# A change to a kernel

A Trainium2 kernel in Tile. Each change is traced through the code before it is run; then its result is given, and at the end why.

## The inputs

From the reference program:

~~~python
D_MODEL = 1024
BATCH = 1
SEQ = 256
DEPTH = 1
GRID_W = 64
CTX_LEN = 256
RET_HEADS = 8
RET_QK_DIM = 64
RET_V_DIM = 128
RET_QK_WIDTH = RET_HEADS * RET_QK_DIM
RET_V_WIDTH = RET_HEADS * RET_V_DIM
CHUNK = 128
ROPE_BASE = 10000.0
FOURIER_GROUPS = 4
FOURIER_GROUP_DIM = 128
FOURIER_WIDTH = FOURIER_GROUPS * FOURIER_GROUP_DIM
Q_OFF = 0
K_OFF = Q_OFF + RET_QK_WIDTH
V_OFF = K_OFF + RET_QK_WIDTH
G_OFF = V_OFF + RET_V_WIDTH
F_OFF = G_OFF + RET_V_WIDTH
IN_COLS = F_OFF + FOURIER_WIDTH
N_BRANCHES = 2
FFN_DIM = 2816
CONV_W = 3
N_MOD = 6
EPS = 1e-6
CHUNK_2 = 64
RMS_EPS = 1e-6
RW_HEADS = 8
RW_HEAD_DIM = 64
RW_WIDTH = RW_HEADS * RW_HEAD_DIM
RW_DECAY_LORA = 64
RW_AAA_LORA = 64
RW_GATE_LORA = 128
RW_GN_EPS = 64e-5
ML_HEADS = 4
ML_HEAD_DIM = 128
ML_WIDTH = ML_HEADS * ML_HEAD_DIM
ML_CONV = 4
ML_NORM_EPS = 1e-5
N_BRANCH = 2
PEER_HEADS = 8
PEER_KEYS = 128
PEER_EXPERTS = PEER_KEYS * PEER_KEYS
PEER_QDIM = 256
PEER_HALF = PEER_QDIM // 2
PEER_TOPK = 16
def setup_inputs(seed=0):
    out = dict(first_inputs(seed))
    for name, value in second_inputs(seed + 1).items():
        if name != "x":
            out[name + "_2"] = value
    return out
def setup_inputs(seed=0):
    import zlib
    import numpy as np
    out = dict(_drawn_inputs(seed))
    spreads = {}
    factors = {'b_mod': 2.731,
     'b_branch_gate': 36.556,
     'conv_b': 6.423,
     'norm1_g_2': 2.767,
     'rw_a0_2': 3.164,
     'rw_k_k_2': 64.0,
     'rw_k_a_2': 4.749,
     'rw_gn_w_2': 41.584,
     'rw_gn_b_2': 41.92,
     'ml_conv_q_b_2': 59.304,
     'ml_conv_k_b_2': 63.312,
     'ml_b_i_2': 64.0,
     'ml_norm_w_2': 39.84,
     'gate_b_2': 7.488,
     'norm2_g_2': 25.536,
     'final_g_2': 7.718}
    for name, (base, spread) in spreads.items():
        noise = np.random.default_rng([zlib.crc32(name.encode()), seed]).standard_normal(out[name].shape)
        drawn = base * np.exp(spread * noise) if base else spread * noise
        out[name] = __import__('jax').numpy.asarray(drawn.astype(out[name].dtype))
    for name, factor in factors.items():
        out[name] = (out[name] * factor).astype(out[name].dtype)
    return out
~~~

## The kernel

This version passes the check below. Parts that the changes do not touch are left out, as marked.

~~~python
import math
from contextlib import ExitStack
import numpy as np
import concourse.bass as bass
import concourse.tile as tile
from concourse import mybir
from concourse._compat import with_exitstack
F32 = mybir.dt.float32
F32R = mybir.dt.float32r
BF16 = mybir.dt.bfloat16
U32 = mybir.dt.uint32
AF = mybir.ActivationFunctionType
ALU = mybir.AluOpType
AX = mybir.AxisListType
PSUM = bass.MemoryType.PSUM
P = 128
T = 256
D = 1024
KT = D // P
NB = T // P
RH = 8
FFN = 2816
NUP = 11
TOPK = 16
PH = 8
NUPS = (11, 11, 11, 11)
EPS = 1e-6
def _blob(parts):
    cols, off, arrs = {}, 0, []
    for name, a in parts:
        a = np.asarray(a, np.float32)
        full = np.zeros((P, int(np.prod(a.shape[1:]))), np.float32)
        full[: a.shape[0]] = a.reshape(a.shape[0], -1)
        cols[name] = (off, a.shape)
        off += full.shape[1]
        arrs.append(full)
    return np.ascontiguousarray(np.concatenate(arrs, axis=1)), cols
def _consts1():
# ... lines 39 to 57 left out
    _DFT = np.ascontiguousarray(np.concatenate([dl[:P], dl[P:], dd], axis=1).astype(np.float32))
    c = np.arange(384)[None, :] - 128 - p[:, None]
    lk = p[:, None] + 128 * np.arange(2)[None, :]
    return [
        ("rot", rot), ("cos", cos), ("sin", sin),
        ("toepa", np.maximum(c, 0)), ("toepb", np.maximum(-c, 0)),
        ("ip1", np.tile(t + 1, (P, 1))), ("rev", np.tile(T - t, (P, 1))),
        ("wl", np.stack([255 - lk, lk], axis=1)),
    ]
def _consts2():
    p = np.arange(P)
    t = np.arange(T)
    same = (p[:, None] // 64) == (p[None, :] // 64)
# ... lines 71 to 88 left out
    return [
# ... lines 90 to 94 left out
        ("reset", np.tile((t % 64 != 0), (P, 1))),
        ("causal", p[:, None] <= p[None, :]),
    ]
def _cols(v):
    return np.asarray(v).reshape(-1, P).T
def _vec1(i):
    parts = [
        ("bmod", _cols(i["b_mod"][0])), ("n1w", _cols(i["norm1_w"][0])), ("n2w", _cols(i["norm2_w"][0])),
        ("fnw", _cols(i["final_norm_w"])), ("bbg", _cols(i["b_branch_gate"][0])),
        ("cw", np.stack([_cols(i["conv_w"][0, j]) for j in range(3)], axis=1)),
        ("cb", _cols(i["conv_b"][0])),
        ("dfp", _cols(np.repeat(i["ret_decay_f"][0], 64))), ("dbp", _cols(np.repeat(i["ret_decay_b"][0], 64))),
        ("dfr", np.broadcast_to(i["ret_decay_f"][0], (P, 8))), ("dbr", np.broadcast_to(i["ret_decay_b"][0], (P, 8))),
        ("cv", np.stack([_cols(i["c"][0]), _cols(i["c_ctx"])], axis=2)),
    ]
    return parts
def _vec2(i):
    g = lambda n: i[n + "_2"][0]
    parts = [
        ("n1g", _cols(g("norm1_g"))), ("mu", _cols(g("rw_mu"))), ("w0", _cols(g("rw_w0"))),
        ("a0", _cols(g("rw_a0"))), ("kk", _cols(g("rw_k_k"))), ("ka", _cols(g("rw_k_a"))),
        ("rk", _cols(g("rw_r_k").reshape(-1))), ("gnw", _cols(g("rw_gn_w"))), ("gnb", _cols(g("rw_gn_b"))),
        ("cqw", np.stack([_cols(g("ml_conv_q_w")[j]) for j in range(4)], axis=1)), ("cqb", _cols(g("ml_conv_q_b"))),
        ("ckw", np.stack([_cols(g("ml_conv_k_w")[j]) for j in range(4)], axis=1)), ("ckb", _cols(g("ml_conv_k_b"))),
        ("mnw", _cols(g("ml_norm_w"))), ("gb", _cols(g("gate_b"))), ("n2g", _cols(g("norm2_g"))),
        ("bi", g("ml_b_i").reshape(4, 1)), ("bf", g("ml_b_f").reshape(4, 1)),
    ]
    return parts
def _chunks(w, width=512):
    k, n = w.shape
    return np.ascontiguousarray(w.reshape(k // P, P, n // width, width).transpose(2, 1, 0, 3))
def _layout(i):
# ... lines 127 to 130 left out
    io = np.ascontiguousarray(np.stack([np.eye(P), np.ones((P, P)), np.ones((P, P)), np.tile(np.arange(P), (P, 1))], axis=1).astype(np.float32))
# ... lines 132 to 134 left out
                          for j in range(NUP)], axis=1)
    w2 = i["w_in_2"][0]
    a = {
        "xt": ft(i["x"][0]), "ct": ft(i["ctx"][0]),
        "vec1": v1, "con1": k1, "cv2": v2, "io": io, "dft": _DFT,
        "lora": np.ascontiguousarray(np.concatenate(
            [np.concatenate([i["rw_w_up_2"][0], i["rw_a_up_2"][0]], axis=0), i["rw_g_up_2"][0]], axis=1)),
        "wmod": _chunks(i["w_mod"][0]), "win": _chunks(i["w_in"][0]),
        "wro": _chunks(i["w_ret_out"][0]), "wfo": _chunks(i["w_four_out"][0]),
        "wbg": _chunks(i["w_branch_gate"][0]), "wo": _chunks(i["w_out"][0]),
        "wup": _chunks(wup),
        "wdn": np.ascontiguousarray(i["w_down"][0].reshape(NUP, 2, P, D).transpose(0, 2, 1, 3)),
        "wrw": _chunks(w2[:, :1536]), "wlo": _chunks(w2[:, 1536:1792], 256),
        "wml": _chunks(w2[:, 1792:3840]), "wif": _chunks(w2[:, 3840:3848], 8), "wg2": _chunks(w2[:, 3848:]),
        "prw": _chunks(i["p_rw_2"][0]), "pml": _chunks(i["p_ml_2"][0]), "wo2": _chunks(i["w_out_2"][0]),
        "wq": _chunks(i["peer_w_q_2"][0]),
        "skt": np.ascontiguousarray(i["peer_sub_keys_2"][0].reshape(16, P, P).transpose(2, 0, 1)),
        "put": np.ascontiguousarray(i["peer_u_2"][0].reshape(P, P, KT, P).transpose(0, 3, 2, 1)),
        "pv": np.ascontiguousarray(i["peer_v_2"][0].reshape(P, P, D)),
        "fg": np.ascontiguousarray(i["final_g_2"].reshape(1, D)),
    }
    return a, (v1c, k1c), v2c
class _Slots:
    def __init__(self, pool, classes):
        self.pool = pool
        self.classes = sorted(classes)
        self.free_ = {c: [f"s{c}_{i}" for i in range(n)] for c, n in classes}
        self.at = {}
    def __call__(self, shape, name, dt=F32):
        n = int(np.prod(shape[1:])) * 4
        c = next(c for c, _ in self.classes if c >= n)
        tag = self.free_[c].pop(0)
        t = self.pool.tile(shape, dt, tag=tag, name=name)
        self.at[name] = (c, tag)
        return t
    def free(self, *names):
        for n in names:
            c, tag = self.at.pop(n)
            self.free_[c].append(tag)
class _Builder:
    def __init__(self, tc, a, v1c, v2c, out, dbg):
        self.tc, self.nc, self.a, self.out, self.dbg = tc, tc.nc, a, out, dbg
        self.v1c, self.v2c = v1c, v2c
        self.beside = None
    def dump(self, name, ap):
        if self.dbg is not None and name in self.dbg:
            self.nc.sync.dma_start(self.dbg[name], ap)
    def ps(self, name, dt=F32):
        return self.pp.tile([P, 512], dt, tag="b", name=name, bufs=4)
    def psd(self, name):
        return self.pp.tile([P, 512], F32, tag="d", name=name, bufs=4)
    def tmp(self, shape, name, dt=F32):
        n = int(np.prod(shape[1:]))
        tag, bufs = next(x for x in (("t1", 6), ("t2", 4)) if int(x[0][1:]) * 256 >= n)
        return self.tp.tile(shape, dt, tag=tag, name=name, bufs=bufs)
    def split(self, src, h, l):
        self.nc.scalar.copy(h, src)
        self.nc.vector.tensor_sub(l, src, h.bitcast(F32))
    def weights(self, src, n=512, kts=2):
        nc = self.nc
        w = kts * n
        v = lambda t: t[:, :w].rearrange("p (k n) -> p k n", k=kts)
        wf = v(self.wp.tile([P, 1024], F32, tag="wf", name="wf", bufs=4))
        wh = v(self.wp.tile([P, 1024], F32R, tag="wh", name="wh", bufs=3))
        wl = v(self.wp.tile([P, 1024], F32R, tag="wl", name="wl", bufs=3))
        nc.sync.dma_start(wf, src)
        self.split(wf, wh, wl)
        return wh, wl
    def mm_b(self, ps, w, xs, k0, kts, c0, start, stop):
        nc, (xh, xl), (wh, wl) = self.nc, xs, w
        for k in range(kts):
            s, e = start and k == 0, stop and k == kts - 1
            p, q = wh[:, k, c0:c0 + P], wl[:, k, c0:c0 + P]
            nc.tensor.matmul(ps, p, xh[:, k0 + k, :], start=s, stop=False, skip_group_check=True)
            nc.tensor.matmul(ps, p, xl[:, k0 + k, :], start=False, stop=False, skip_group_check=True)
            nc.tensor.matmul(ps, q, xh[:, k0 + k, :], start=False, stop=e, skip_group_check=True)
    def mm_a(self, ps, w, xs, k0, kts, b, n, start, stop):
        nc, (xh, xl), (wh, wl) = self.nc, xs, w
        for k in range(kts):
            s, e = start and k == 0, stop and k == kts - 1
            x, y = xh[:, k0 + k, b * P:(b + 1) * P], xl[:, k0 + k, b * P:(b + 1) * P]
            nc.tensor.matmul(ps, x, wh[:, k, :n], start=s, stop=False)
            nc.tensor.matmul(ps, x, wl[:, k, :n], start=False, stop=False)
            nc.tensor.matmul(ps, y, wh[:, k, :n], start=False, stop=e)
    def lin(self, src, kts, n, bs=(), as_=()):
        pb = [[self.psd("psb").rearrange("p (a t) -> p a t", a=2) for _ in range(n // 256)] for _ in bs]
        pa = [[self.psd("psa") for _ in range(NB)] for _ in as_]
        st = min(1024 // n, kts)
        for k0 in range(0, kts, st):
            w = self.weights(src[:, k0:k0 + st], n, st)
            if self.beside is not None:
                self.beside()
            s, e = k0 == 0, k0 + st == kts
            for (x, _), pl in zip(bs, pb):
                for i in range(n // P):
                    self.mm_b(pl[i // 2][:, i % 2], w, x, k0, st, i * P, s and i % 2 == 0, e)
            for (x, _), pl in zip(as_, pa):
                for b in range(NB):
                    self.mm_a(pl[b][:, :n], w, x, k0, st, b, n, s, e)
        for (_, f), pl in zip(bs, pb):
            for i, ps in enumerate(pl):
                f(ps, 2 * i)
        for (_, f), pl in zip(as_, pa):
            for b, ps in enumerate(pl):
                f(ps[:, :n], b)
    def rstd(self, xt):
        nc = self.nc
        ps = self.psd("pss")
        for k in range(KT):
            sq = self.tmp([P, T], "sq")
            nc.scalar.activation(sq, xt[:, k], AF.Square)
            nc.tensor.matmul(ps[:, :T], self.ones, sq, start=k == 0, stop=k == KT - 1)
        r = self.tmp([P, T], "rstd")
        nc.scalar.activation(r, ps[:, :T], AF.Sqrt, bias=self.eps, scale=1.0 / D)
        nc.vector.reciprocal(r, r)
        return r
    def normed(self, xt, r, mul, add, name):
        nc, S = self.nc, self.S
        if name == "hx":
            h, l = (self.hp.tile([P, KT, T], F32R, tag=i, name=name + i) for i in "hl")
        else:
            h, l = (S([P, KT, T], name + i, F32R) for i in "hl")
        for k in range(KT):
            t = self.tmp([P, T], "nt")
            nc.vector.tensor_mul(t, xt[:, k], r)
            if add is None:
                nc.vector.tensor_scalar(t, t, mul[:, k:k + 1], None, op0=ALU.mult)
            else:
                nc.vector.tensor_scalar(t, t, mul[:, k:k + 1], add[:, k:k + 1], op0=ALU.mult, op1=ALU.add)
            self.split(t, h[:, k], l[:, k])
        return h, l
    def blob(self, src, cols, name, tag, width):
        t = self.cp.tile([P, width], F32, tag=tag, name=name)
        self.nc.sync.dma_start(t[:, :src.shape[1]], src)
        def get(n):
            o, shp = cols[n]
            w = int(np.prod(shp[1:]))
            ap = t[:shp[0], o:o + w]
            if len(shp) == 3:
                ap = ap.rearrange("p (a b) -> p a b", a=shp[1])
            return ap
        return get
    def block1(self, xt):
        nc, tc, a, S = self.nc, self.tc, self.a, self.S
        V = self.V1
        xct = S([P, KT, T], "xct")
        nc.sync.dma_start(xct, a["ct"])
        ident, ones = self.ident, self.ones
        cp = self.gp
        cs = cp.tile([P, KT, 2], F32, name="cs")
        nc.scalar.activation(cs, V("cv"), AF.Silu)
        mod = cp.tile([P, 48], F32, name="mod")
        modc = cp.tile([P, 16], F32, name="modc")
        def mod_load(j, k0):
            wf = self.wp.tile([P, 1024], F32, tag="wf", name="wf", bufs=4).rearrange("p (k n) -> p k n", k=2)
            nc.sync.dma_start(wf, a["wmod"][j][:, k0:k0 + 2])
            return wf
        def mod_pe(j):
            ps = self.ps("psm")
            for k0 in range(0, KT, 2):
                wf = mod_load(j, k0)
                for k in range(2):
                    nc.tensor.matmul(ps[:2], cs[:, k0 + k, :], wf[:, k, :], start=k0 + k == 0, stop=k0 + k == KT - 1)
            row = self.tmp([2, 512], "mrow")
            nc.scalar.copy(row, ps[:2])
            pt = self.ps("pst").rearrange("p (n c) -> p n c", c=2)
            for n in range(4):
                nc.tensor.transpose(pt[:, n, :], row[:, n * P:(n + 1) * P], ident[:2, :2])
            b = V("bmod")[:, 4 * j:4 * j + 4]
            nc.vector.tensor_add(mod[:, 4 * j:4 * j + 4], pt[:, :4, 0], b)
            nc.vector.tensor_add(modc[:, 4 * j:4 * j + 4], pt[:, :4, 1], b)
        def mod_dve(j):
            acc = self.tmp([P, 512], "macc")
            for k0 in range(0, KT, 2):
                wf = mod_load(j, k0)
                for k in range(2):
                    if k0 + k == 0:
                        nc.vector.tensor_scalar(acc, wf[:, k], cs[:, 0, 0:1], None, op0=ALU.mult)
                    else:
                        nc.vector.scalar_tensor_tensor(acc, wf[:, k], cs[:, k0 + k, 0:1], acc, op0=ALU.mult, op1=ALU.add)
            pt = self.ps("pst")
            for n in range(4):
                nc.tensor.matmul(pt[:, n:n + 1], acc[:, n * P:(n + 1) * P], ones[:, 0:1], start=True, stop=True)
            nc.vector.tensor_add(mod[:, 4 * j:4 * j + 4], pt[:, :4], V("bmod")[:, 4 * j:4 * j + 4])
        for j in range(4):
            mod_pe(j)
        self.C1 = C = self.blob(a["con1"], self.v1c[1], "con1", "blob", self.wid)
        m1 = cp.tile([P, 2, KT], F32, name="m1")
        nc.vector.scalar_tensor_tensor(m1[:, 0], mod[:, 8:16], 1.0, V("n1w"), op0=ALU.add, op1=ALU.mult)
        nc.vector.scalar_tensor_tensor(m1[:, 1], modc[:, 8:16], 1.0, V("n1w"), op0=ALU.add, op1=ALU.mult)
        r = self.rstd(xt)
        rc = self.rstd(xct)
        hx = self.normed(xt, r, m1[:, 0], mod[:, 0:8], "hx")
        hc = self.normed(xct, rc, m1[:, 1], modc[:, 0:8], "hc")
        S.free("xct")
        lgp = cp.tile([P, 2, 4], F32, name="lgp")
        lgr = cp.tile([P, 2, 8], F32, name="lgr")
        for i, (s, d) in enumerate((("dfp", "dfr"), ("dbp", "dbr"))):
            nc.scalar.activation(lgp[:, i], V(s), AF.Exp)
            nc.scalar.activation(lgr[:, i], V(d), AF.Exp)
        nc.vector.tensor_scalar(lgp, lgp, -1.0, None, op0=ALU.mult)
        nc.vector.tensor_scalar(lgr, lgr, -1.0, None, op0=ALU.mult)
        wl = C("wl")
        wctx = cp.tile([P, 2, 2, 8], F32, name="wctx")
        for i in range(2):
            for b in range(2):
                t = self.tmp([P, 8], "wct")
                nc.vector.tensor_scalar(t, lgr[:, i], wl[:, i, b:b + 1], None, op0=ALU.mult)
                nc.scalar.activation(wctx[:, i, b], t, AF.Exp)
        kt = S([P, 4, T], "kt")
        kw = S([P, 2, 2, 512], "kw")
        def rope(dst, scale):
            def consume(ps, n0):
                s = self.tmp([P, 2, T], "rs")
                nc.scalar.activation(s, ps, AF.Copy, scale=scale)
                pr = self.ps("psr").rearrange("p (a t) -> p a t", a=2)
                for i in range(2):
                    nc.tensor.matmul(pr[:, i], C("rot"), s[:, i], start=True, stop=True)
                u = self.tmp([P, 2, T], "ru")
                nc.vector.tensor_mul(u, pr, C("sin")[:, None, :].to_broadcast([P, 2, T]))
                d = dst[:, n0:n0 + 2]
                nc.vector.tensor_mul(d, s, C("cos")[:, None, :].to_broadcast([P, 2, T]))
                nc.vector.tensor_add(d, d, u)
            return consume
        def kctx(ps, b):
            ps = ps.rearrange("p (h d) -> p h d", h=8)
            for i in range(2):
                nc.vector.tensor_mul(kw[:, i, b].rearrange("p (h d) -> p h d", h=8), ps,
                                     wctx[:, i, b, :, None].to_broadcast([P, 8, 64]))
        self.lin(a["win"][1], KT, 512, bs=[(hx, rope(kt, 1.0))], as_=[(hc, kctx)])
        qt = S([P, 4, T], "qt")
        self.lin(a["win"][0], KT, 512, bs=[(hx, rope(qt, 0.125))])
        v = S([P, 2, D], "v")
        vc = S([P, 2, D], "vc")
        for j in range(2):
            def copy_to(dst, j=j):
                def f(ps, b):
                    nc.scalar.copy(dst[:, b, j * 512:(j + 1) * 512], ps)
                return f
            self.lin(a["win"][2 + j], KT, 512, as_=[(hc, copy_to(vc)), (hx, copy_to(v))])
        S.free("hch", "hcl")
        st = S([P, 2, 4, P], "st")
        for i in range(2):
            ps = self.ps("psst").rearrange("p (a e) -> p a e", a=4)
            for h in range(RH):
                for b in range(2):
                    nc.tensor.matmul(ps[64 * (h % 2):64 * (h % 2) + 64, h // 2, :], kw[:, i, b, h * 64:(h + 1) * 64],
                                     vc[:, b, h * P:(h + 1) * P], start=b == 0, stop=b == 1)
            nc.scalar.copy(st[:, i], ps)
        S.free("kw", "vc")
        self.dump("qt", qt)
        self.dump("kt", kt)
        self.dump("st", st)
        stat = cp.tile([P, 2, RH, 2], F32, name="stat")
        o = S([P, 2, D], "o")
        for h in range(RH):
            rows = slice(64 * (h % 2), 64 * (h % 2) + 64)
            if h % 2 == 0:
                qd = self.tmp([P, 2, T], "qd")
                for i, n in enumerate(("ip1", "rev")):
                    nc.scalar.activation(qd[:, i], C(n), AF.Exp, scale=lgp[:, i, h // 2:h // 2 + 1])
                    nc.vector.tensor_mul(qd[:, i], qd[:, i], qt[:, h // 2])
            e = self.tmp([P, 384], "toe")
            nc.vector.tensor_scalar(e, C("toepb"), lgr[:, 1, h:h + 1], None, op0=ALU.mult)
            nc.vector.scalar_tensor_tensor(e, C("toepa"), lgr[:, 0, h:h + 1], e, op0=ALU.mult, op1=ALU.add)
            nc.scalar.activation(e, e, AF.Exp)
            nc.vector.tensor_add(e[:, 128:256], e[:, 128:256], ident)
            ps = self.ps("pssc").rearrange("p (a t) -> p a t", a=2)
            pt = self.tmp([P, 2, T], "pt")
            for j in range(2):
                nc.tensor.matmul(ps[:, j], kt[rows, h // 2, j * P:(j + 1) * P], qt[rows, h // 2, :], start=True, stop=True)
                nc.vector.tensor_mul(pt[:, j], ps[:, j], e[:, 128:384] if j == 0 else e[:, 0:256])
            po = self.ps("pso")
            for b in range(2):
                q = po[:, b * P:(b + 1) * P]
                for j in range(2):
                    nc.tensor.matmul(q, pt[:, j, b * P:(b + 1) * P], v[:, j, h * P:(h + 1) * P], start=j == 0, stop=False)
                for i in range(2):
                    nc.tensor.matmul(q, qd[rows, i, b * P:(b + 1) * P], st[rows, i, h // 2, :], start=False, stop=i == 1)
            for b in range(2):
                bs = self.tmp([P, 6], "bs")
                nc.vector.bn_stats(bs, po[:, b * P:(b + 1) * P])
                nc.vector.bn_aggr(stat[:, b, h], bs)
            nc.scalar.copy(o[:, :, h * P:(h + 1) * P], po[:, :256].rearrange("p (b e) -> p b e", b=2))
        self.dump("o", o)
        gs = S([P, 2, D], "gs")
        for j in range(2):
            def silu(ps, b, j=j):
                nc.scalar.activation(gs[:, b, j * 512:(j + 1) * 512], ps, AF.Silu)
            self.lin(a["win"][4 + j], KT, 512, as_=[(hx, silu)])
            mod_dve(4 + j)
        f = S([P, 2, 512], "f")
        def fcopy(ps, b):
            nc.scalar.copy(f[:, b], ps)
        self.lin(a["win"][6], KT, 512, as_=[(hx, fcopy)])
        mod_dve(10)
        mod_dve(11)
        gr = S([P, KT, T], "gr")
        gf = S([P, KT, T], "gf")
        for j in range(4):
            def gates(ps, n0, j=j):
                for i in range(2):
                    n = 4 * j + n0 + i
                    nc.scalar.activation((gr if n < 8 else gf)[:, n % 8], ps[:, i], AF.Sigmoid, bias=V("bbg")[:, n:n + 1])
            self.lin(a["wbg"][j], KT, 512, bs=[(hx, gates)])
            mod_dve(6 + j)
        foh = S([P, 4, T], "foh", F32R)
        fol = S([P, 4, T], "fol", F32R)
        dl = self.wp.tile([P, 1024], F32, tag="wf", name="dl", bufs=4)
        nc.sync.dma_start(dl, a["dft"][:, :1024])
        dl = dl.rearrange("p (b t) -> p b t", b=2)
        dd = self.tmp([P, 256], "dd")
        nc.sync.dma_start(dd, a["dft"][:, 1024:])
        for g in range(4):
            ps = self.ps("psf")
            for b in range(2):
                nc.tensor.matmul(ps, f[:, b, g * P:(g + 1) * P], dl[:, b, :], start=b == 0, stop=b == 1)
            s = self.tmp([P, 2, T], "fs")
            nc.scalar.copy(s, ps.rearrange("p (a t) -> p a t", a=2))
            pz = self.ps("psz")
            for i in range(2):
                nc.tensor.matmul(pz[:, :T], dd[:, i * P:(i + 1) * P], s[:, i], start=i == 0, stop=i == 1)
            self.split(pz[:, :T], foh[:, g], fol[:, g])
        S.free("f")
        S.free("v", "kt", "qt", "st")
        rs = cp.tile([P, 2, RH], F32, name="rs8")
        nc.scalar.activation(rs, stat[:, :, :, 1], AF.Sqrt, bias=self.eps)
        nc.vector.reciprocal(rs, rs)
        for b in range(2):
            for h in range(RH):
                hs = slice(h * P, (h + 1) * P)
                nc.vector.tensor_scalar(o[:, b, hs], o[:, b, hs], stat[:, b, h, 0:1], rs[:, b, h:h + 1],
                                        op0=ALU.subtract, op1=ALU.mult)
            nc.vector.tensor_mul(o[:, b], o[:, b], gs[:, b])
        roh, rol = (self.hp.tile([P, KT, T], F32R, tag=i, name="ro" + i) for i in "hl")
        for b in range(2):
            for q in range(2):
                pt = self.ps("pstr").rearrange("p (a t) -> p a t", a=4)
                for i in range(4):
                    nc.tensor.transpose(pt[:, i], o[:, b, (4 * q + i) * P:(4 * q + i + 1) * P], ident)
                self.split(pt, roh[:, 4 * q:4 * q + 4, b * P:(b + 1) * P], rol[:, 4 * q:4 * q + 4, b * P:(b + 1) * P])
        S.free("gs", "o")
        mh, ml = self.merge(gr, gf, (a["wro"], KT, (roh, rol)), (a["wfo"], 4, (foh, fol)))
        S.free("foh", "fol", "gr", "gf")
        for j in range(2):
            def yout(ps, n0, j=j):
                for i in range(2):
                    n = 4 * j + n0 + i
                    nc.vector.scalar_tensor_tensor(xt[:, n], ps[:, i], mod[:, 16 + n:17 + n], xt[:, n], op0=ALU.mult, op1=ALU.add)
            self.lin(a["wo"][j], KT, 512, bs=[((mh, ml), yout)])
        S.free("mh", "ml")
        self.dump("x1", xt)
        m2 = cp.tile([P, KT], F32, name="m2")
        nc.vector.scalar_tensor_tensor(m2, mod[:, 32:40], 1.0, V("n2w"), op0=ALU.add, op1=ALU.mult)
        r = self.rstd(xt)
        h2 = self.normed(xt, r, m2, mod[:, 24:32], "hx")
        cw, cb = V("cw"), V("cb")
        acc = [self.ps("acc").rearrange("p (a t) -> p a t", a=2) for _ in range(4)]
        def down(j, fh, fl):
            for k in range(2):
                w = self.weights(a["wdn"][j][:, k:k + 1], D, 1)
                for n in range(8):
                    self.mm_b(acc[n // 2][:, n % 2], w, (fh[:, k:k + 1], fl[:, k:k + 1]), 0, 1, n * P,
                              j == 0 and k == 0 and n % 2 == 0, j == NUP - 1 and k == 1)
        late = None
        for j in range(NUP):
            act = {}
            def conv(ps, n0, j=j):
                cv = self.tmp([P, 2, T], "cv")
                for i in range(2):
                    n = (0 if n0 == 0 else 22) + 2 * j + i
                    nc.scalar.activation(cv[:, i], ps[:, i], AF.Identity, bias=cb[:, n:n + 1], scale=cw[:, 1, n:n + 1])
                    nc.vector.scalar_tensor_tensor(cv[:, i, 1:], ps[:, i, :T - 1], cw[:, 0, n:n + 1], cv[:, i, 1:], op0=ALU.mult, op1=ALU.add)
                    nc.vector.scalar_tensor_tensor(cv[:, i, :T - 1], ps[:, i, 1:], cw[:, 2, n:n + 1], cv[:, i, :T - 1], op0=ALU.mult, op1=ALU.add)
                act[n0] = cv
            self.lin(a["wup"][j], KT, 512, bs=[(h2, conv)])
            nc.scalar.activation(act[0], act[0], AF.Gelu_apprx_tanh)
            nc.vector.tensor_mul(act[0], act[0], act[2])
            fh = S([P, 2, T], "fh%d" % j, F32R)
            fl = S([P, 2, T], "fl%d" % j, F32R)
            self.split(act[0], fh, fl)
            if j:
                down(j - 1, *late)
                S.free("fh%d" % (j - 1), "fl%d" % (j - 1))
            late = (fh, fl)
        down(NUP - 1, *late)
        S.free("fh%d" % (NUP - 1), "fl%d" % (NUP - 1))
        for n in range(8):
            nc.vector.scalar_tensor_tensor(xt[:, n], acc[n // 2][:, n % 2], mod[:, 40 + n:41 + n], xt[:, n], op0=ALU.mult, op1=ALU.add)
        self.dump("mod", mod)
        self.dump("x2", xt)
        r = self.rstd(xt)
        for k in range(KT):
            nc.vector.tensor_mul(xt[:, k], xt[:, k], r)
            nc.vector.tensor_scalar(xt[:, k], xt[:, k], V("fnw")[:, k:k + 1], None, op0=ALU.mult)
        self.dump("x3", xt)
    def merge(self, gr, gf, one, two):
        nc, S = self.nc, self.S
        for j in range(2):
            def first(ps, n0, j=j):
                n = 4 * j + n0
                nc.vector.tensor_mul(gf[:, n:n + 2], ps, gf[:, n:n + 2])
            self.lin(two[0][j], two[1], 512, bs=[(two[2], first)])
        mh = S([P, KT, T], "mh", F32R)
        ml = S([P, KT, T], "ml", F32R)
        for j in range(2):
            def second(ps, n0, j=j):
                n = 4 * j + n0
                nc.vector.tensor_mul(gr[:, n:n + 2], ps, gr[:, n:n + 2])
                nc.vector.tensor_add(gr[:, n:n + 2], gr[:, n:n + 2], gf[:, n:n + 2])
                self.split(gr[:, n:n + 2], mh[:, n:n + 2], ml[:, n:n + 2])
            self.lin(one[0][j], one[1], 512, bs=[(one[2], second)])
        return mh, ml
    def block2(self, xt, C, V):
        nc, tc, a, S = self.nc, self.tc, self.a, self.S
        r = self.rstd(xt)
        hx = self.normed(xt, r, V("n1g"), None, "hx")
        pre = {}
        def early():
            for n in ("mq", "mk", "og"):
                pre[n] = S([P, 4, T], n)
            for n in ("gr", "gf"):
                pre[n] = S([P, KT, T], n)
        self.early, self.pre = early, pre
        rho, gc = self.ml_gates(hx, C, V)
        yr = self.rwkv(hx, C, V)
        ym = self.mlstm(hx, C, V, rho, gc)
        gr, gf = pre["gr"], pre["gf"]
        for j in range(4):
            def gates(ps, n0, j=j):
                for i in range(2):
                    n = 4 * j + n0 + i
                    nc.scalar.activation((gr if n < 8 else gf)[:, n % 8], ps[:, i], AF.Sigmoid, bias=V("gb")[:, n:n + 1])
            self.lin(a["wg2"][j], KT, 512, bs=[(hx, gates)])
        mh, ml = self.merge(gr, gf, (a["prw"], 4, yr), (a["pml"], 4, ym))
        S.free("yrh", "yrl", "ymh", "yml", "gr", "gf")
        for j in range(2):
            def yout(ps, n0, j=j):
                n = 4 * j + n0
                nc.vector.tensor_add(xt[:, n:n + 2], ps, xt[:, n:n + 2])
            self.lin(a["wo2"][j], KT, 512, bs=[((mh, ml), yout)])
        S.free("mh", "ml")
        self.dump("x4", xt)
    def rwkv(self, hx, C, V):
        nc, tc, a, S = self.nc, self.tc, self.a, self.S
        ident, rp = self.ident, self.gp
        omu = rp.tile([P, 14], F32, name="omu")
        nc.vector.tensor_scalar(omu, V("mu"), -1.0, 1.0, op0=ALU.mult, op1=ALU.add)
        def shift(dst, m0):
            def consume(ps, n0):
                for i in range(2):
                    d, m = dst[:, n0 + i], m0 + n0 + i
                    nc.scalar.activation(d, ps[:, i], AF.Copy, scale=omu[:, m:m + 1])
                    nc.vector.scalar_tensor_tensor(d[:, 1:], ps[:, i, :T - 1], V("mu")[:, m:m + 1], d[:, 1:], op0=ALU.mult, op1=ALU.add)
            return consume
        zl = self.tmp([P, 2, T], "zl")
        self.lin(a["wlo"][0], KT, 256, bs=[(hx, shift(zl, 12))])
        self.early()
        zk = S([P, 4, T], "zk")
        self.lin(a["wrw"][1], KT, 512, bs=[(hx, shift(zk, 4))])
        zr = S([P, 4, T], "zr")
        self.lin(a["wrw"][0], KT, 512, bs=[(hx, shift(zr, 0))])
        zv = S([P, 4, T], "zv")
        self.lin(a["wrw"][2], KT, 512, bs=[(hx, shift(zv, 8))])
        lora = self.wp.tile([P, 1024], F32, tag="wf", name="lora", bufs=4)
        nc.sync.dma_start(lora, a["lora"])
        nc.scalar.activation(zl[:64, 0], zl[:64, 0], AF.Tanh)
        nc.scalar.activation(zl[:, 1], zl[:, 1], AF.Sigmoid)
        lw = S([P, 4, T], "lw")
        at = S([P, 4, T], "at")
        gt = S([P, 4, T], "grw")
        for n in range(4):
            cs = slice(n * P, (n + 1) * P)
            ps = self.ps("psl")
            nc.tensor.matmul(ps[:, :T], lora[:64, cs], zl[:64, 0], start=True, stop=True)
            nc.scalar.activation(lw[:, n], ps[:, :T], AF.Sigmoid, bias=V("w0")[:, n:n + 1])
            ps = self.ps("psl")
            nc.tensor.matmul(ps[:, :T], lora[64:, cs], zl[64:, 0], start=True, stop=True)
            nc.scalar.activation(at[:, n], ps[:, :T], AF.Sigmoid, bias=V("a0")[:, n:n + 1])
            ps = self.ps("psl")
            nc.tensor.matmul(ps[:, :T], lora[:, 512 + n * P:512 + (n + 1) * P], zl[:, 1], start=True, stop=True)
            nc.scalar.copy(gt[:, n], ps[:, :T])
        kk = S([P, 4, T], "kkn")
        pn = self.ps("psn")
        for n in range(4):
            nc.vector.tensor_scalar(kk[:, n], zk[:, n], V("kk")[:, n:n + 1], None, op0=ALU.mult)
            sq = self.tmp([P, T], "sqk")
            nc.scalar.activation(sq, kk[:, n], AF.Square)
            nc.tensor.matmul(pn[:8, :T], C("hs")[:, n], sq, start=n == 0, stop=n == 3)
        nr = self.tmp([8, T], "nr")
        nc.scalar.activation(nr, pn[:8, :T], AF.Sqrt)
        nc.vector.tensor_scalar(nr, nr, 1e-12, None, op0=ALU.max)
        nc.vector.reciprocal(nr, nr)
        kr = S([P, 4, 2, 2, P], "kr")
        bt = S([P, 4, T], "bt")
        bon = S([P, 4, T], "bon")
        oka = rp.tile([P, 4], F32, name="oka")
        nc.vector.tensor_scalar(oka, V("ka"), -1.0, 1.0, op0=ALU.mult, op1=ALU.add)
        pend = rp.tile([P, 4, 4], F32, name="pend")
        sp = lambda x: x.rearrange("p (b t) -> p b t", b=2)
        for n in range(4):
            nc.vector.tensor_scalar(lw[:, n], lw[:, n], -math.exp(-0.5), None, op0=ALU.mult)
            cl = self.tmp([P, T], "cl")
            nc.vector.tensor_tensor_scan(cl, C("reset"), lw[:, n], 0.0, op0=ALU.mult, op1=ALU.add)
            pm = self.tmp([P, T], "pm")
            nc.vector.tensor_sub(pm, cl, lw[:, n])
            nc.scalar.activation(pm, pm, AF.Exp)
            pd = self.tmp([P, T], "pd")
            nc.scalar.activation(pd, cl, AF.Exp)
            nc.scalar.activation(cl, cl, AF.Exp, scale=-1.0)
            nc.vector.tensor_copy(pend[:, n], pd.rearrange("p (c t) -> p c t", c=4)[:, :, 63])
            ps = self.ps("psn")
            nc.tensor.matmul(ps[:, :T], C("hst")[:, n], nr, start=True, stop=True)
            nc.vector.tensor_mul(kk[:, n], kk[:, n], ps[:, :T])
            nc.vector.tensor_mul(kr[:, n, :, 0], sp(kk[:, n]), sp(pm))
            nc.vector.tensor_mul(kr[:, n, :, 1], sp(zr[:, n]), sp(pd))
            nc.vector.tensor_mul(bt[:, n], kk[:, n], at[:, n])
            nc.vector.tensor_mul(bt[:, n], bt[:, n], cl)
            nc.vector.tensor_scalar(at[:, n], at[:, n], V("ka")[:, n:n + 1], oka[:, n:n + 1], op0=ALU.mult, op1=ALU.add)
            nc.vector.tensor_mul(zk[:, n], zk[:, n], at[:, n])
            sq = self.tmp([P, T], "sqb")
            nc.vector.scalar_tensor_tensor(sq, zr[:, n], V("rk")[:, n:n + 1], zk[:, n], op0=ALU.mult, op1=ALU.mult)
            ps = self.ps("psbo")
            nc.tensor.matmul(ps[:, :T], C("bones"), sq, start=True, stop=True)
            nc.vector.tensor_mul(bon[:, n], ps[:, :T], zv[:, n])
            nc.vector.tensor_mul(zk[:, n], zk[:, n], cl)
        S.free("lw", "at", "kkn", "zr")
        rm = C("rwmask").rearrange("p a t -> p (a t)")
        zs = [self.cp.tile([P, 4, 64], F32, name="zs%d" % i) for i in range(4)]
        nc.vector.memset(zs[0], 0.0)
        yt = S([P, 4, T], "yt")
        for b in range(2):
            bs = slice(b * P, (b + 1) * P)
            tm = {}
            for name, src in (("b", bt), ("k", zk), ("v", zv), ("q", None)):
                d = S([P, 4, P], "tm" + name)
                ps = self.ps("pstm").rearrange("p (a t) -> p a t", a=4)
                for n in range(4):
                    nc.tensor.transpose(ps[:, n], kr[:, n, b, 0] if src is None else src[:, n, bs], ident)
                nc.scalar.copy(d, ps)
                tm[name] = d.rearrange("p n d -> p (n d)")
            mts = [S([P, 4, 4, P], "mt%d" % i) for i in range(2)]
            mt = lambda h, i: mts[h // 4][:, h % 4, i]
            rt = S([P, RH, P], "rt")
            tt = S([P, RH, P], "tt")
            for h in range(RH):
                rows = slice(64 * (h % 2), 64 * (h % 2) + 64)
                ps = self.ps("psmt")
                rhs = kr[rows, h // 2, b].rearrange("p a t -> p (a t)")
                nc.tensor.matmul(ps[:, :256], bt[rows, h // 2, bs], rhs, start=True, stop=True)
                nc.tensor.matmul(ps[:, 256:], zk[rows, h // 2, bs], rhs, start=True, stop=True)
                nc.vector.tensor_mul(mts[h // 4][:, h % 4].rearrange("p (c a) t -> p c (a t)", c=2), ps.rearrange("p (c a) -> p c a", c=2),
                                     rm[:, None, :].to_broadcast([P, 2, 256]))
            idb = ident[:, None, :].to_broadcast([P, 4, P])
            for g in range(2):
                ys = slice(4 * g, 4 * g + 4)
                nc.vector.tensor_mul(rt[:, ys], mts[g][:, :, 0], C("lev1t")[:, None, :].to_broadcast([P, 4, P]))
                nc.vector.tensor_sub(rt[:, ys], idb, rt[:, ys])
                ps = self.ps("pstt").rearrange("p (a t) -> p a t", a=4)
                for y in range(4):
                    nc.tensor.transpose(ps[:, y], rt[:, 4 * g + y], ident)
                nc.scalar.copy(tt[:, ys], ps)
# ... lines 697 to 787 left out
    def ml_gates(self, hx, C, V):
        nc, a = self.nc, self.a
        ident, mp = self.ident, self.gp
        wif = self.cp.tile([P, KT, 8], F32, name="wif")
        nc.sync.dma_start(wif, a["wif"][0])
        ps = self.ps("psi")
# ... lines 794 to 812 left out
        rho = mp.tile([4, T], F32, name="rho")
# ... lines 814 to 816 left out
        gc = mp.tile([P, 2, 2, 4], F32, name="gc")
        ps = self.ps("psgc").rearrange("p (a c) -> p a c", c=4)
# ... lines 819 to 824 left out
    def mlstm(self, hx, C, V, rho, gc):
# ... lines 826 to 829 left out
            def consume(ps, n0):
                for i in range(2):
                    n = n0 + i
                    d = dst[:, n]
                    nc.scalar.activation(d, ps[:, i], AF.Identity, bias=V(bias)[:, n:n + 1], scale=V(w)[:, 3, n:n + 1])
                    for j in range(3):
                        o = 3 - j
                        nc.vector.scalar_tensor_tensor(d[:, o:], ps[:, i, :T - o], V(w)[:, j, n:n + 1], d[:, o:], op0=ALU.mult, op1=ALU.add)
                d = dst[:, n0:n0 + 2]
                nc.scalar.activation(d, d, AF.Silu)
                if scale is not None:
                    nc.vector.tensor_scalar(d, d, scale, None, op0=ALU.mult)
# ... lines 842 to 844 left out
        va = self.cp.tile([P, 2, 4, P + 1], F32, name="va")
        nc.vector.memset(va[:, :, :, P:], 1.0)
        def vcopy(ps, b):
            nc.scalar.copy(va[:, b, :, :P], ps.rearrange("p (h d) -> p h d", h=4))
        self.lin(a["wml"][2], KT, 512, as_=[(hx, vcopy)])
        og = self.pre["og"]
        def osig(ps, n0):
            nc.scalar.activation(og[:, n0:n0 + 2], ps, AF.Sigmoid)
        self.lin(a["wml"][3], KT, 512, bs=[(hx, osig)])
        num = S([P, 2, 4, P], "num")
        den = mp.tile([P, 2, 4], F32, name="den")
        stat = mp.tile([P, 2, 4, 2], F32, name="mstat")
        for h in range(4):
# ... lines 858 to 860 left out
            for s in range(2):
# ... lines 862 to 868 left out
                nc.tensor.matmul(ps[:, :n], kt[:, h, t0:t0 + P], qt[:, h, t0:], start=True, stop=True)
                pt = self.tmp([P, T], "mpt")
                nc.vector.tensor_mul(pt[:, :n], ps[:, :n], e[:, :n])
                pts.append(pt)
            for b in range(2):
                po = self.ps("psmo")
# ... lines 875 to 883 left out
        vr = mp.tile([P, 2, 4], F32, name="vr")
# ... lines 885 to 904 left out
    def residual(self, xt):
        nc = self.nc
        self.acc = [[self.ps("acc") for _ in range(2)] for _ in range(NB)]
        for b in range(NB):
            for k in range(KT):
                nc.tensor.matmul(self.acc[b][k // 4][:, k % 4 * P:(k % 4 + 1) * P], xt[:, k, b * P:(b + 1) * P], self.ident,
                                 start=k % 4 == 0, stop=False, skip_group_check=True)
    def k2(self, shape, name, dt=F32):
        return self.kp.tile(shape, dt, tag="k", name=name, bufs=6)
    def ksm(self, shape, name, dt=F32):
        return self.kp.tile(shape, dt, tag="m", name=name, bufs=8)
# ... lines 916 to 918 left out
        def best(v, i, x):
            nc.vector.max(v[:, 0:8], x)
            nc.vector.max_index(i[:, 0:8], v[:, 0:8], x)
            nc.vector.match_replace(x, v[:, 0:8], x, neg)
            nc.vector.max(v[:, 8:16], x)
            nc.vector.max_index(i[:, 8:16], v[:, 8:16], x)
# ... lines 925 to 962 left out
    def experts(self, th, tl):
        nc, a, kp = self.nc, self.a, self.kp
        ident, iota = self.ident, self.iota
        W = self.bp.tile([P, P, T], F32, name="W")
        self.pick = [kp.tile([P, 3, PH, TOPK], F32, tag="pick", name="pick%d" % b, bufs=3) for b in range(NB)]
# ... lines 968 to 971 left out
        def settle(keep=0):
            while len(late) > keep:
                late.pop(0)()
        def put(ps):
            n, t0 = self.n, 4 * self.m
            if t0 < T:
                nc.scalar.activation(W[:, n:n + 2, t0:], ps[:, :, t0:], AF.Gelu)
            if t0:
                g = self.k2([P, 2, T], "g")[:, :, :t0]
                nc.scalar.activation(g, ps[:, :, :t0], AF.Gelu)
                nc.vector.tensor_mul(W[:, n:n + 2, :t0], W[:, n:n + 2, :t0], g)
            self.n += 2
        def up(between=None):
# ... lines 985 to 990 left out
            if n % 2 == 0:
                self.ups = self.psd("psu").rearrange("p (a t) -> p a t", a=2)
            ps = self.ups
            self.mm_b(ps[:, n % 2], w, (th, tl), 0, KT, 0, n % 2 == 0, True)
            if n % 2:
                late.append(lambda: put(ps))
        def onehot(m):
            p = pt[4 * m // P]
            ts = slice(4 * m % P, 4 * m % P + 4)
            q1 = self.k2([P, 4, P], "q1")
            q2 = self.k2([P, 4, P], "q2")
            for i in range(4):
                t = 4 * m % P + i
                nc.vector.tensor_scalar(q1[:, i], iota, p[:, 0, t:t + 1], p[:, 2, t:t + 1], op0=ALU.is_equal, op1=ALU.mult)
            nc.vector.tensor_tensor(q2, iota[:, None, :].to_broadcast([P, 4, P]), p[:, 1, ts, None].to_broadcast([P, 4, P]), op=ALU.is_equal)
            return q1, q2
        def gates(q1, q2):
            ps = self.psd("psg").rearrange("p (a t) -> p a t", a=4)
            for i in range(4):
                nc.tensor.matmul(ps[:, i], q2[:, i], q1[:, i], start=True, stop=True)
            def put():
                n, t0 = self.n, 4 * self.m
                v = W[:, :, t0:t0 + 4].rearrange("p i t -> p t i")
                if n:
                    nc.vector.tensor_mul(v[:, :, :n], ps[:, :, :n], v[:, :, :n])
                if n < P:
                    nc.scalar.copy(v[:, :, n:], ps[:, :, n:])
                self.m += 1
            return put
        todo = []
        def beside():
            while todo:
                if next(todo[0], 0) is None:
                    return
                todo.pop(0)
        for j in range(4):
            def cq(ps, n0):
                nc.scalar.copy(q[n0 // 2], ps)
# ... lines 1029 to 1034 left out
            sk = self.wp.tile([P, 1024], F32, tag="wf", name="sk", bufs=4)[:, :512].rearrange("p (a t) -> p a t", a=4)
            nc.sync.dma_start(sk, a["skt"][:, 4 * j:4 * j + 4])
            for b in range(NB):
                ps = self.psd("psco").rearrange("p (a t) -> p a t", a=4)
                for i in range(4):
                    nc.tensor.matmul(ps[:, i], q[i // 2][:, i % 2, b * P:(b + 1) * P], sk[:, i], start=True, stop=True)
# ... lines 1041 to 1045 left out
        while todo:
            up(beside)
        pt = []
        for b in range(NB):
            ps = self.psd("pspt").rearrange("p (a t) -> p a t", a=4)
            for i in range(3):
                nc.tensor.transpose(ps[:, i], self.pick[b][:, i].rearrange("p h k -> p (h k)"), ident)
            pt.append(kp.tile([P, 3, P], F32, tag="pick", name="pickt%d" % b, bufs=3))
            nc.scalar.copy(pt[b], ps[:, :3])
        G = T // 4
        left = P - self.un
        q = onehot(0)
        for m in range(G):
            def step(m=m):
                nonlocal q
                r, q = q, onehot(m + 1) if m + 1 < G else None
                settle()
                late.append(gates(*r))
# ... lines 1064 to 1081 left out
        fg = self.wp.tile([P, 1024], F32, tag="wf", name="fg", bufs=4)
# ... lines 1083 to 1097 left out
def tile_blocks(ctx, tc, a, v1c, v2c, out, dbg=None):
    nc = tc.nc
    k = _Builder(tc, a, v1c, v2c, out, dbg)
    gp = k.gp = ctx.enter_context(tc.tile_pool(name="g", bufs=1))
    k.hp = ctx.enter_context(tc.tile_pool(name="h", bufs=1))
    k.wp = ctx.enter_context(tc.tile_pool(name="wp", bufs=1))
    k.pp = ctx.enter_context(tc.tile_pool(name="pp", bufs=1, space=PSUM))
    for n, v in (("eps", EPS), ("eps_gn", 64e-5), ("eps_ml", 1e-5)):
        t = gp.tile([P, 1], F32, name=n)
        nc.vector.memset(t, v)
        setattr(k, n, t)
    io = gp.tile([P, 4, P], F32, name="io")
# ... lines 1110 to 1112 left out
    with ExitStack() as c0:
        k.cp = c0.enter_context(tc.tile_pool(name="cb", bufs=1))
        k.S = _Slots(c0.enter_context(tc.tile_pool(name="s", bufs=1)), [(2048, 7), (4096, 12), (8192, 6)])
        k.tp = c0.enter_context(tc.tile_pool(name="t", bufs=1))
# ... lines 1117 to 1122 left out
        C = V = k.blob(a["cv2"], v2c, "cv2", "blob", wid)
# ... lines 1124 to 1126 left out
    with ExitStack() as c1:
        k.bp = c1.enter_context(tc.tile_pool(name="w", bufs=1))
        k.kp = c1.enter_context(tc.tile_pool(name="k", bufs=1))
        k.experts(th, tl)
def kernel(**inputs):
    import concourse.bacc as _bacc
    from concourse.bass_utils import run_bass_kernel_spmd as _run
    nc = _bacc.Bacc("TRN2", target_bir_lowering=False, num_devices=1)
    arrays, v1c, v2c = _layout(inputs)
    aps = {n: nc.dram_tensor(f"in_{n}_dram", v.shape, mybir.dt.from_np(v.dtype), kind="ExternalInput").ap()
           for n, v in arrays.items()}
    out = nc.dram_tensor("out_0_dram", (1, T, D), F32, kind="ExternalOutput").ap()
    with tile.TileContext(nc) as tc:
        tile_blocks(tc, aps, v1c, v2c, out)
    r = _run(nc, [{f"in_{n}_dram": v for n, v in arrays.items()}], core_ids=[0])
    return r.results[0]["out_0_dram"]
~~~

## The check

Each version is built for the chip and then run in the instruction-level simulator with its race detector on. The run must end, and the outputs must be finite and agree with the reference within bounds. A version can fail by a data race, a semaphore race, a deadlock, NaN or inf, wrong values, a read of memory that it has not written, or a refusal by the build. The simulator fills memory that was never written with NaN and refuses most reads of bytes that still belong to an earlier tile. Tile gives a tile its slot at its first write; tiles of one tag take their slots in the order in which the code first writes them, while other ready work may be reordered; a deadlock over slots is found when the kernel is built.

## Change 1, to the kernel above

~~~diff
--- before.py
+++ after.py
@@ -312,7 +312,7 @@
                         nc.vector.tensor_scalar(acc, wf[:, k], cs[:, 0, 0:1], None, op0=ALU.mult)
                     else:
                         nc.vector.scalar_tensor_tensor(acc, wf[:, k], cs[:, k0 + k, 0:1], acc, op0=ALU.mult, op1=ALU.add)
-            pt = self.ps("pst")
+            pt = self.psd("pst")
             for n in range(4):
                 nc.tensor.matmul(pt[:, n:n + 1], acc[:, n * P:(n + 1) * P], ones[:, 0:1], start=True, stop=True)
             nc.vector.tensor_add(mod[:, 4 * j:4 * j + 4], pt[:, :4], V("bmod")[:, 4 * j:4 * j + 4])
@@ -427,8 +427,6 @@
         def fcopy(ps, b):
             nc.scalar.copy(f[:, b], ps)
         self.lin(a["win"][6], KT, 512, as_=[(hx, fcopy)])
-        mod_dve(10)
-        mod_dve(11)
         gr = S([P, KT, T], "gr")
         gf = S([P, KT, T], "gf")
         for j in range(4):
@@ -437,7 +435,8 @@
                     n = 4 * j + n0 + i
                     nc.scalar.activation((gr if n < 8 else gf)[:, n % 8], ps[:, i], AF.Sigmoid, bias=V("bbg")[:, n:n + 1])
             self.lin(a["wbg"][j], KT, 512, bs=[(hx, gates)])
-            mod_dve(6 + j)
+            if j in (0, 3):
+                mod_dve(6 + (j > 0))
         foh = S([P, 4, T], "foh", F32R)
         fol = S([P, 4, T], "fol", F32R)
         dl = self.wp.tile([P, 1024], F32, tag="wf", name="dl", bufs=4)
@@ -481,6 +480,7 @@
                 for i in range(2):
                     n = 4 * j + n0 + i
                     nc.vector.scalar_tensor_tensor(xt[:, n], ps[:, i], mod[:, 16 + n:17 + n], xt[:, n], op0=ALU.mult, op1=ALU.add)
+            mod_dve(8 + j)
             self.lin(a["wo"][j], KT, 512, bs=[((mh, ml), yout)])
         S.free("mh", "ml")
         self.dump("x1", xt)
@@ -513,6 +513,8 @@
             fh = S([P, 2, T], "fh%d" % j, F32R)
             fl = S([P, 2, T], "fl%d" % j, F32R)
             self.split(act[0], fh, fl)
+            if j in (3, 6):
+                mod_dve(10 + (j > 3))
             if j:
                 down(j - 1, *late)
                 S.free("fh%d" % (j - 1), "fl%d" % (j - 1))
~~~

### Trace

1. The diff, hunk by hunk.
 - Hunk 1: `pt` in `mod_dve` moves from `self.ps` (PSUM tag "b", 4 bufs) to `self.psd` (tag "d", 4 bufs), shape `[P, 512]` F32 either way.
 - Hunk 2: the calls `mod_dve(10)` and `mod_dve(11)` after the `fcopy` lin are removed.
 - Hunk 3: the `wbg` loop calls `mod_dve(6 + (j > 0))` only for j 0 and 3.
 - Hunk 4: `mod_dve(8 + j)` goes before each `wo` lin.
 - Hunk 5: the FFN loop calls `mod_dve(10 + (j > 3))` at j 3 and 6, after the split of `act[0]` and before `down(j - 1, ...)`.
 - Each call touches tag "wf" (4 loads), one "t2" tile `macc`, one "d" bank and four columns of `mod`.

2. Is every column of `mod` still written? `mod_pe(0..3)` gives 0:16. The `win` loop, unchanged, gives `mod_dve(4)` and `(5)`, 16:24. In the `wbg` loop, j=0 gives 6+False=6, columns 24:28; j=1 and 2 give none; j=3 gives 6+True=7, columns 28:32. The `wo` loop gives 8 and 9, 32:40. The FFN gives 10+False=10 at j=3, 40:44, and 11 at j=6, 44:48. Chunks 4 to 11 occur once each; 48 columns are filled.

3. Does each write come before its first read in the code?
 - `yout` reads `mod[:, 16 + n:17 + n]`, n 0..7: chunks 4 and 5, done long before.
 - `m2` reads `mod[:, 32:40]` after the `wo` loop, so after chunks 8 and 9.
 - `normed(xt, r, m2, mod[:, 24:32], "hx")` comes after 6 and 7.
 - The last read, `mod[:, 40 + n:41 + n]`, stands after the FFN loop and after `down(NUP - 1, *late)`; chunk 11 was issued in trip 6.
 Tile derives the waits from that order, so no column is read unwritten.

4. Are the operands of a late `mod_dve` still alive? `cs` comes from `cp = self.gp`, and no later printed `gp` tile of `block1` carries that name (mod, modc, m1, lgp, lgr, wctx, stat, rs8, m2). `V("bmod")` lies in the same blob as `V("cb")`, read in `conv`, and `V("fnw")`, read at the end, so the blob must live through the FFN. `self.ones` is read again by the final `rstd`. The lines that make `ones` and `V1` are left out, but these later reads need the same bytes.

5. PSUM tag "b" during the FFN: `acc` is four `self.ps("acc")` tiles, first written in `down(0)` at j=1 and read only after the loop. All four "b" banks are held through trips 3 and 6. Would a late `mod_dve` need a fifth? `pt = self.psd("pst")` takes it from "d" instead, so no. The `conv` path, `lin` and the final `rstd` take no "b" tile before the `acc` reads.

6. Tag "d", 4 slots. In the `wbg` loop, `lin` with one `bs` entry takes 512//256 = 2 tiles, consumed by `gates` before the call; `pt` is the third in rotation. In the `wo` loop the call precedes `lin`, whose tiles are created inside it. In the FFN at j=3, the two `psb` tiles are drained by `conv`, then `pt`, then the two of trip 4. Live count in code order never exceeds 2, so no cycle can form.

7. Tag "t2", 4 slots: `macc` is 512 elements, and so is `cv`. At j=3 the first-write order is cv 2a, 2b, 3a, 3b, macc, 4a, 4b. `macc` takes a slot freed by 2a or 2b, whose last readers, the split and the `tensor_mul`, were in trip 2. Trip 4 takes slots already released by the readers of the tiles before it, 3a having been released by its own split. Trip 6 is identical in form. Tag "wf": each mod load is released by its own DVE reads; the `down` loads queue behind. The holders never wait for a later tile.

8. Does `start=True` of the four `pt` matmuls harm an open accumulation? At j=3 the `acc` groups are open from `down(0)` and `down(1)`. The Trainium skill's PSUM page says a starting matmul clears the bits of its whole 2 KiB bank, on the quadrants it writes, and of no other bank. `pt` fills one bank by itself, apart from the four `acc` banks, and each of its columns is a single complete group, so clearing between them loses nothing. The `psb` groups are stopped before the call.

9. Engine legality: the `tensor_add` reads one PSUM operand, `pt[:, :4]`, and one SBUF operand, as the skill permits for VectorE. Indices such as `a["wmod"][7]` are plain integers. SBUF tags do not grow.

10. Weighing: no fault was found. The riskiest new access is the `pt` write in the FFN while `acc` holds every "b" bank, closed by `pt = self.psd("pst")`. The forecast is that the version passes.

Verdict before the run: it passes the check (chance of passing: 95 in 100).

### Result

The version passed the check.

## Why change 1 passed

A near version deadlocked:

~~~text
DeadlockException: Deadlock detected!
Tile pst_3628 (needed by I-3629, InstMatmult from kernel.py::317) is waiting for a slot of tag 'b' of pool 'pp' (bufs=4); all of that tag's slots are held by acc_2919, acc_2920, acc_2921, acc_2922.
Tile wh_5476 (needed by I-5479, InstTensorCopy from kernel.py::191) is waiting for a slot of tag 'wh' (without tag= or offset=, a tile's tag is its name) of pool 'wp' (bufs=3); all of that tag's slots are held by wh_5374, wh_5404, wh_5446.
[cut]
~~~

From that version to this one:

~~~diff
--- before.py
+++ after.py
@@ -313,5 +313,5 @@
                     else:
                         nc.vector.scalar_tensor_tensor(acc, wf[:, k], cs[:, k0 + k, 0:1], acc, op0=ALU.mult, op1=ALU.add)
-            pt = self.ps("pst")
+            pt = self.psd("pst")
             for n in range(4):
                 nc.tensor.matmul(pt[:, n:n + 1], acc[:, n * P:(n + 1) * P], ones[:, 0:1], start=True, stop=True)
~~~

The late `mod_dve` calls at trips 3 and 6 could most easily break on PSUM slots. The four `acc` tiles from `self.ps("acc")` fill tag "b" (`bufs=4`) from `down(0)` in trip 1 until the loop after `down(NUP - 1, *late)`. `pt = self.psd("pst")` takes its bank from tag "d", whose `psb` pair `conv` has drained by then.

The near version differs only in that line, with `self.ps("pst")`. Its message says `pst_3628` waits for tag "b", all held by `acc_2919` to `acc_2922`. The call is likely the one in trip 3, `mod_dve(10)`, the first after the `acc` tiles fill the tag.

The wait cannot end by reordering. The reads that release `acc` use `mod[:, 40 + n:41 + n]`; columns 40:44 come from that `pst`, and 44:48 from the next `pst`, behind it in the tag. So each `acc` release waits for a tile that waits for an `acc` slot. The `wh_5476` line is likely a consequence.

The slot limit comes from the code and the message. The pre-change kernel keeps `self.ps("pst")` safely because it calls `mod_dve(10)` and `mod_dve(11)` before any `acc` tile exists.

On a chip. No chip run of this version is shown, and a pass in the simulator leaves that open.

The trace in hindsight. The forecast was right. Step 5 decided it: it asked whether a late call needs a fifth "b" bank and closed that with `self.psd`; the near run shows that the bank would not come.

Step 6 is false as worded: "Live count in code order never exceeds 2". The `lin` over `win[2 + j]` has two `as_` entries, so 2 × `NB` = 4 "d" tiles are live. At the `mod_dve` sites traced, the count is 2 at most, so its conclusion stands.

The result settles the build's slot order, columns 24:48 arriving before their reads, and blob lifetime for this run. Step 4 leaned on left-out lines for `ones` and `V1`, closing them through later printed reads.

To carry over. When a helper that takes a PSUM tile is moved into a span where long-lived accumulators fill its tag, check that it draws from another tag, and whether those accumulators' release depends on the helper's own output.
